# A change to a kernel

A Trainium2 kernel in raw Bass. Each change is traced through the code before it is run; then its result is given, and at the end why.

## The inputs

From the reference program:

~~~python
D_MODEL = 1024
BATCH = 1
SEQ = 512
DEPTH = 1
CHUNK = 64
EPS = 1e-6
NEG_INF = -1e30
ATT_HEADS = 8
ATT_HEAD_DIM = 64
ATT_WIDTH = ATT_HEADS * ATT_HEAD_DIM
LEFT_CHUNKS = 8
BAND_CHUNKS = LEFT_CHUNKS + 1
BAND = BAND_CHUNKS * CHUNK
REL_MAX = 128
REL_BUCKETS = (CHUNK - 1) + REL_MAX + 1
SSM_WIDTH = D_MODEL - ATT_WIDTH
SSM_GROUP = 16
SSM_GROUPS = SSM_WIDTH // SSM_GROUP
SSM_STATE = 64
MIX_WIDTH = ATT_WIDTH + SSM_WIDTH
IN_WIDTH = 3 * ATT_WIDTH + SSM_WIDTH
MEM_LEN = 256
MEM_HEADS = 4
MEM_HEAD_DIM = D_MODEL // MEM_HEADS
PEER_HEADS = 8
PEER_KEYS = 128
PEER_EXPERTS = PEER_KEYS * PEER_KEYS
PEER_TOPK = 16
PEER_QDIM = 256
PEER_BLOCK = 128
DEPTH_2 = 2
Q_BLOCK = 128
ROPE_THETA = 10000.0
NORM_EPS = 1e-6
D_FF = 2816
DIFF_HEADS = 4
DIFF_HEAD_DIM = 64
DIFF_V_DIM = 2 * DIFF_HEAD_DIM
SB_HEADS = 8
SB_HEAD_DIM = 64
A_QK_WIDTH = 2 * DIFF_HEADS * DIFF_HEAD_DIM
A_V_WIDTH = DIFF_HEADS * DIFF_V_DIM
B_WIDTH = SB_HEADS * SB_HEAD_DIM
MLA_HEADS = 16
MLA_Q_RANK = 512
def setup_inputs(seed=0):
    out = dict(first_inputs(seed))
    for name, value in second_inputs(seed + 1).items():
        if name != "x":
            out[name + "_2"] = value
    return out
def setup_inputs(seed=0):
    import zlib
    import numpy as np
    out = dict(_drawn_inputs(seed))
    spreads = {}
    factors = {'att_q_g': 3.472,
     'att_k_g': 3.114,
     'ssm_lam_re': 8.0,
     'ssm_b_glu': 8.0,
     'att_out_g': 3.081,
     'ssm_out_g': 3.051,
     'norm_mem_g': 8.0,
     'norm_memkv_g': 8.0,
     'mem_q_g': 8.0,
     'mem_k_g': 8.0,
     'norm_peer_g': 2.921,
     'ffn_norm_2': 5.378,
     'mix_norm_2': 4.374,
     'diff_q_norm_2': 8.0,
     'diff_k_norm_2': 8.0,
     'diff_subln_2': 8.0,
     'mla_q_norm_2': 8.0,
     'mla_kv_norm_2': 8.0,
     'mla_qk_norm_q_2': 8.0,
     'mla_qk_norm_k_2': 8.0,
     'xm_norm_2': 8.0,
     'xm_mem_norm_2': 8.0,
     'xm_q_norm_2': 8.0,
     'xm_k_norm_2': 8.0}
    for name, (base, spread) in spreads.items():
        noise = np.random.default_rng([zlib.crc32(name.encode()), seed]).standard_normal(out[name].shape)
        drawn = base * np.exp(spread * noise) if base else spread * noise
        out[name] = jnp.asarray(drawn.astype(out[name].dtype))
    for name, factor in factors.items():
        out[name] = (out[name] * factor).astype(out[name].dtype)
    return out
~~~

## The kernel

This version passes the check below. Parts that the changes do not touch are left out, as marked.

~~~python
from contextlib import ExitStack, nullcontext
import concourse.bass as bass
from concourse import mybir
F32 = mybir.dt.float32
F32R = mybir.dt.float32r
U32 = mybir.dt.uint32
ALU = mybir.AluOpType
ACT = mybir.ActivationFunctionType
AXX = mybir.AxisListType.X
P = 128
SEQ = 512
TB = SEQ // P
DM = 1024
DC = DM // P
# ... lines 15 to 28 left out
ONES, WINDOW, IDENT, ROT64, ROT96, MINUS_TRI, LATER, IOTA = range(8)
# ... lines 30 to 33 left out
        self.sem = ctx.enter_context(nc.semaphore(name))
        self.base = 0
    def at(self, n):
        return self.base + n
    def close(self, n):
        self.base += n
class Following:
    def __init__(self, x, gain, high, low, split_at, rest_at, ready):
        self.x, self.gain, self.high, self.low = x, gain, high, low
        self.split_at, self.rest_at, self.ready = split_at, rest_at, ready
class After:
    def __init__(self, done, split, taken):
        self.done, self.split, self.taken = done, split, taken
    def bank_free(self, pe, b):
        if b in self.taken:
            pe.wait_ge(self.done.sem, self.done.at(self.taken[b]))
# ... lines 50 to 53 left out
def build(nc, pages_dram, mats_dram, cols_dram, x_dram, mem_dram, bias_dram, rope_dram, ssm_dram,
          lam_dram, keys_dram, vecs_dram, spread_dram, groups_dram, u_dram, y_dram, gate_dram, acts_dram, out, cols,
          n_pages):
    with ExitStack() as ctx:
# ... lines 58 to 78 left out
        newton = arena[:, 9472:10496].rearrange("p (a n) -> p a n", a=2)
        tokens = params[:, 480:512]
        def MH(k):
            return arena[:, 10496 + k * 512:11008 + k * 512]
        bank = [ctx.enter_context(nc.psum_tensor(f"bank{b}", [P, 512], F32)) for b in range(8)]
# ... lines 84 to 104 left out
        full = sig("full")
        free = sig("free")
# ... lines 107 to 111 left out
        masked_h = sig("masked_h")
        h_split = sig("h_split")
        made = sig("made")
# ... lines 115 to 122 left out
        rotated = sig("rotated")
# ... lines 124 to 141 left out
        def f32r(ap):
            return bass.AP(rounded[ap.tensor.name], ap.offset, ap.ap)
        def part_of(ap):
            return f32r(ap).bitcast(F32)
        def stream(sp, first, count, between=None):
# ... lines 147 to 151 left out
        def high_part(act, p):
            if p < page.total:
                act.wait_ge(slot_full[p % RING], 16 * (p // RING + 1))
                if p >= HIGHS:
                    act.wait_ge(page_used.sem, p - HIGHS + 2)
                nc.scalar.activation(f32r(page_high(p)), slot(p), ACT.Copy).then_inc(masked_pages.sem, 1)
# ... lines 158 to 171 left out
        def mat(i):
            return mats[:, i, :]
        def gcol(name, k=0):
            at = cols[name] + k
            return col[:, at:at + 1]
# ... lines 177 to 182 left out
        step, arg, turns, sin, cos, mag, mag8, den, zr, fr, fi, t0, t1, c2, s2, minus_fi = (v[:, j, :] for j in range(16))
# ... lines 184 to 198 left out
        with nc.Block() as block:
# ... lines 200 to 213 left out
            def _(act):
# ... lines 215 to 219 left out
                nc.scalar.activation(mag8, t0, ACT.Exp, scale=float(chunk)).then_inc(exped.sem, 1)
# ... lines 221 to 258 left out
        def turn_tables(link):
# ... lines 260 to 332 left out
            link.eng.sem_inc(tables_made.sem, 1)
# ... lines 334 to 372 left out
        def split_scaled(act, x, gain, high, nk, at_start=False, start=0):
            for k in range(start, nk):
# ... lines 375 to 378 left out
                nc.scalar.activation(f32r(high(k)), x(k), ACT.Identity,
                                     scale=gcol(gain, k)).then_inc(masked_h.sem, 1)
        def rest_scaled(dve, x, gain, high, low, nk, done=0, start=0):
            for k in range(start, nk):
                dve.wait_ge(masked_h.sem, masked_h.at(done + k + 1))
# ... lines 384 to 386 left out
        def sum_squares(dve, link, squares, nk, done=0):
            for k in range(1, nk):
                dve.wait_ge(squared.sem, squared.at(done + k + 1))
# ... lines 390 to 410 left out
        def project(src, high, nk, n, parts, by="act", norms=None, split=True, squares=None, early=2, keep=None,
                    fetch=None, at_start=False, beside=None, budget=5.2, also=None, product=None, between_pages=None, gelu=None, gated=None, within=None,
                    following=None, after=None):
            first = page.start
            counts = [(p[1] * nk + 7) // 8 if p[0] == "features" else nk // 2 for p in parts]
            count = sum(counts)
# ... lines 417 to 419 left out
            uses = sum(p[1] * (ns if p[0] == "features" else 1) for p in parts)
# ... lines 421 to 423 left out
            def blocks():
                use, start = 0, first
# ... lines 426 to 435 left out
            with (nc.Block() if within is None else nullcontext(within)) as block:
# ... lines 437 to 451 left out
                def _(pe):
# ... lines 453 to 455 left out
                    def between(use, end=False):
                        while waiting and (use >= early or end):
                            kind, j = waiting.pop(0)
                            x, gain, width, k0, k1, rms = norms[j]
# ... lines 460 to 471 left out
                    use, start = 0, first
                    for part, c in zip(parts, counts):
                        if part[0] == "features":
                            tiles = part[1] * nk
                            for b in range(part[1]):
                                for j, (k0, k1) in enumerate(segments):
                                    if use >= BANKS:
                                        pe.wait_ge(free.sem, free.at(use - BANKS + 1))
# ... lines 480 to 499 left out
                        else:
                            tb = part[1]
                            for k in range(nk):
# ... lines 503 to 508 left out
                                for t in range(tb):
                                    if k == 0 and use + t >= BANKS:
                                        pe.wait_ge(free.sem, free.at(use + t - BANKS + 1))
# ... lines 512 to 514 left out
                                    out = bank[(use + t) % BANKS][:, 0:512]
                                    w_high, w_low = page_high(p)[:, cut], slot(p)[:, cut]
                                    low_last = nc.tensor.matmul(out, f32r(high(k)[:, tk]), f32r(w_low),
                                                                start=(k == 0), stop=False)
                                    nc.tensor.matmul(out, f32r(src(k)[:, tk]), f32r(w_high), start=False, stop=False)
                                    last = nc.tensor.matmul(out, f32r(high(k)[:, tk]), f32r(w_high), start=False,
# ... lines 521 to 523 left out
                                    if k % 2 == 1 and t == tb - 1:
                                        low_last.then_inc(page_used.sem, 1)
                            use += tb
# ... lines 527 to 532 stand in the diff
                    if norms is not None:
                        for j, (x, gain, width, k0, k1, rms) in enumerate(norms):
                            if after is not None and after.split < k1:
                                act.wait_ge(after.done.sem, after.done.at(0))
                            split_scaled(act, x, gain, lambda k, k0=k0: high(k0 + k), k1 - k0, at_start,
                                         after.split if after is not None else 0)
                        high_part(act, done)
                        for j, (x, gain, width, k0, k1, rms) in enumerate(norms):
                            for k in range(k1 - k0):
# ... lines 542 to 559 stand in the diff
                            rows = gelu[0](k).rearrange("p (j c) -> p c j", j=chunk)
                            nc.scalar.activation(gelu[2](k).rearrange("p (c j) -> p c j", j=chunk), rows, ACT.Gelu)
                            nc.scalar.activation(f32r(high(k)).rearrange("p (c j) -> p c j", j=chunk), rows,
                                                 ACT.Gelu).then_inc(masked_h.sem, 1)
                    elif split:
                        for k in range(nk):
                            nc.scalar.activation(f32r(high(k)), src(k), ACT.Copy).then_inc(masked_h.sem, 1)
                    for use, part, b, j, need in blocks():
                        if also is not None and use == 5:
                            act.wait_ge(shifted.sem, shifted.at(1))
                            dots = params[:, 256:258]
                            nc.scalar.activation(dots, dots, ACT.Exp).then_inc(exped.sem, 1)
                        while done < min(need + 1, first + count - 1) + LEAD + 1 and done < first + count + LEAD:
# ... lines 573 to 582 stand in the diff
                            part[2](b, bank[use % BANKS][:, 0:m]).then_inc(free.sem, 1)
                @block.vector
                def _(dve):
# ... lines 586 to 593 left out
                    if norms is not None:
                        for j, (x, gain, width, k0, k1, rms) in enumerate(norms):
# ... lines 596 to 599 left out
                        for j, (x, gain, width, k0, k1, rms) in enumerate(norms):
# ... lines 601 to 603 left out
                            token_roots(link, tok(j), bank[7][:, 4 * j:4 * j + tb_all],
                                        width).then_inc(inverted.sem, 1)
                            if at_start:
                                some(4.0)
                    elif gelu is not None:
                        for k in range(nk):
                            if k == 0:
                                dve.wait_ge(y_in.sem, y_in.at(16 * 32))
                            nc.vector.tensor_tensor(gelu[0](k), gelu[0](k), gelu[1](k), ALU.add).then_inc(made.sem, 1)
                        for k in range(nk):
                            dve.wait_ge(masked_h.sem, masked_h.at(k + 1))
                            nc.vector.tensor_tensor(f32r(src(k)), gelu[2](k), part_of(high(k)),
                                                    ALU.subtract).then_inc(h_split.sem, 1)
                    elif split:
                        for k in range(nk):
                            dve.wait_ge(masked_h.sem, masked_h.at(k + 1))
                            nc.vector.tensor_tensor(f32r(src(k)), src(k), part_of(high(k)),
                                                    ALU.subtract).then_inc(h_split.sem, 1)
                    if norms is not None or by == "dve":
                        kept = 0
                        for use, part, b, j, need in blocks():
                            if following is not None:
                                for k in following.rest_at.get(use, ()):
                                    dve.wait_ge(masked_h.sem, masked_h.at(own + k + 1))
# ... lines 628 to 631 left out
                            if norms is not None:
# ... lines 633 to 641 left out
                                dve.wait_ge(full.sem, full.at(use + 1))
                                m = n if part[0] == "features" else 512
                                part[2](b, bank[use % BANKS][:, 0:m], r, link).then_inc(free.sem, 1)
                            else:
                                dve.wait_ge(full.sem, full.at(use + 1))
                                part[2](b, bank[use % BANKS][:, 0:n], link).then_inc(free.sem, 1)
                            if keep is not None and use >= 2 and kept < nk:
                                x, gain, rms = norms[0][0], norms[0][1], norms[0][5]
# ... lines 650 to 657 left out
                    if gated is not None:
                        for b in range(uses):
                            dve.wait_ge(free.sem, free.at(b + 1))
# ... lines 661 to 668 left out
            if gelu is not None:
                made.close(nk)
                y_in.close(16 * 32)
            full.close(uses)
            free.close(uses)
            if split:
                masked_h.close(nk)
                h_split.close(nk)
            if norms is not None:
                squared.close(nk)
# ... lines 679 to 685 stand in the diff
            rms = small[0:32, :]
            sums = bank[0 if taken is None else 7]
            mean = newton[0:32, 0, :]
            count = len(units)
            turns = (rope[3] if len(rope) > 3 else count) if rope is not None else 0
            long = [unit[0][0].shape[1] for unit in units]
            gains = list(dict.fromkeys(unit[2] for unit in units[0:turns]))
            gained = arena[:, 2048:2304].rearrange("p (g m) -> p g m", g=2)
            with (nc.Block() if within is None else nullcontext(within)) as block:
                @block.sync
                def _(sp):
                    sp.dma_start(spread[:, 0:count], spread_dram[:, 0:count]).then_inc(loaded.sem, 16)
                    if then is not None:
                        then(sp)
# ... lines 700 to 705 stand in the diff
                        if taken is not None and taken[u] is not None:
                            act.wait_ge(free.sem, free.at(taken[u]))
                        for c, ch in enumerate(chunks):
                            last = nc.scalar.activation(sq[:, u % 2, c, 0:long[u]], ch, ACT.Square)
                        last.then_inc(squared.sem, 1)
                    act.wait_ge(summed.sem, summed.at(count))
                    if taken is not None:
                        act.wait_ge(free.sem, free.at(0))
                    nc.scalar.activation(rms, sums[0:32, :], ACT.Ln, bias=gcol("eps")[0:32],
                                         scale=1.0 / width).then_inc(act_step.sem, 1)
                    act.wait_ge(act_step.sem, act_step.at(1))
                    nc.scalar.activation(rms, rms, ACT.Exp, scale=-0.5).then_inc(rooted.sem, 1)
                @block.tensor
                def _(pe):
                    if within is not None and taken is None:
                        pe.wait_ge(made2.sem, made2.at(0))
                    def rotate(u):
                        if u == 0:
# ... lines 724 to 735 stand in the diff
                            last = nc.tensor.matmul(sums[0:32, 0:long[u]],
                                                    mats[:, window[0], window[1] + 30 - 2 * u:window[1] + 62 - 2 * u],
                                                    sq[:, u % 2, c, 0:long[u]], start=(u == 0 and c == 0),
# ... lines 739 to 746 stand in the diff
                        if u >= 3:
                            pe.wait_ge(weighed.sem, weighed.at(u - 2))
                        nc.tensor.matmul(bank[1 + u % 3][:, 0:long[u]], spread[:, u, :], small[:, 0:long[u]], start=True,
                                         stop=True).then_inc(full.sem, 1)
                @block.vector
                def _(dve):
                    link = Dve(dve, dve_step)
                    if taken is not None:
# ... lines 755 to 764 stand in the diff
                            dve.wait_ge(copied.sem, copied.at(u))
                            ins = nc.vector.tensor_tensor(ch, ch, rest[:, (u - 1) % 2, :], ALU.add)
                            if u == turns:
                                link(ins)
# ... lines 769 to 775 stand in the diff
                                                           op0=ALU.mult, op1=ALU.mult).then_inc(copied.sem, 1)
                    dve.wait_ge(act_step.sem, act_step.at(1))
                    nc.vector.tensor_scalar(mean, sums[0:32, :], 1.0 / width, EPS, ALU.mult, ALU.add)
                    dve.wait_ge(rooted.sem, rooted.at(1))
                    b = newton[0:32, 1, :]
# ... lines 781 to 785 left out
                    dve.sem_inc(inverted.sem, 1)
                    for u, (chunks, window, gain) in enumerate(units):
# ... lines 788 to 807 left out
        def attention(heads, nkeys, causal, bias=None, prob=None, turned_at=1536, table_at=5632):
            nb = nkeys // P
            units = [(h, qb) for h in range(len(heads)) for qb in range(TB)]
# ... lines 811 to 945 left out
        def paired_attention(heads, nkeys, prob, probT, bias=None, table=None):
            nb = nkeys // P
            units = [(2 * p + s, qb) for p in range(len(heads) // 2) for qb in range(TB) for s in range(2)]
# ... lines 949 to 959 left out
            with nc.Block() as block:
                if bias is not None:
# ... lines 962 to 970 left out
                    def _(pool):
                        for p in range(len(heads) // 2):
                            pool.wait_ge(drawn.sem, drawn.at(32 * (p + 1)))
                            for h in (2 * p, 2 * p + 1):
                                nc.gpsimd.memset(table[0:64, h % 4, 448:512], NEG).then_inc(made.sem, 1)
# ... lines 976 to 1018 left out
                def _(dve):
                    link = Dve(dve, dve_step)
                    def shift(u):
# ... lines 1022 to 1024 left out
                        if bias is not None:
                            if qb == 0 and h % 2 == 0:
                                dve.wait_ge(made.sem, made.at(h + 2))
# ... lines 1028 to 1100 left out
        def stick_breaking(heads, outs):
            units = [(2 * p + s, kb) for p in range(len(outs)) for kb in reversed(range(TB)) for s in range(2)]
# ... lines 1103 to 1112 left out
            with nc.Block() as block:
                @block.gpsimd
                def _(pool):
                    nc.gpsimd.memset(minus_ones, -1.0).then_inc(made.sem, 1)
                @block.tensor
                def _(pe):
                    pe.wait_ge(made.sem, made.at(1))
# ... lines 1120 to 1161 left out
                def _(act):
# ... lines 1163 to 1170 left out
                    def shrink(u):
# ... lines 1172 to 1174 left out
                        nc.scalar.activation(e[:, u % 4, s], e[:, u % 4, s], ACT.Exp,
                                             scale=-1.0).then_inc(turned.sem, 1)
                    def soften(u):
# ... lines 1178 to 1180 left out
                        nc.scalar.activation(e[:, u % 4, s], e[:, u % 4, s], ACT.Ln,
                                             bias=gcol("one")).then_inc(exped.sem, 1)
# ... lines 1183 to 1222 left out
        def swiglu(layer, half_, store=False, within=None, following=None, after=None):
# ... lines 1224 to 1238 left out
            with (nc.Block() if within is None else nullcontext(within)) as block:
# ... lines 1240 to 1298 left out
                def _(act):
# ... lines 1300 to 1307 left out
                    nc.scalar.activation(tok[1], bank[7][:, 0:TB], ACT.Sqrt, bias=gcol("eps"),
                                         scale=1.0 / DM).then_inc(rooted.sem, 1)
# ... lines 1310 to 1321 left out
                    if following is not None:
                        for k in range(DC - 1):
                            act.wait_ge(drawn.sem, drawn.at(k + 1))
                            nc.scalar.activation(f32r(following.high(k)), following.x(k), ACT.Identity,
                                                 scale=gcol(following.gain, k)).then_inc(masked_h.sem, 1)
# ... lines 1327 to 1385 left out
        def state_chunks(uT, block):
# ... lines 1387 to 1397 left out
            within = [arena[:, 10496 + 1024 * c:11520 + 1024 * c].rearrange("p (l n) -> p l n", l=chunk) for c in range(4)]
# ... lines 1399 to 1573 left out
        def peer():
# ... lines 1575 to 1617 left out
            def quads_of(r):
                done = [min(n_quads, max(0, n - gate_row) * n_quads // gate_rows) for n in (r, r + 1)]
                return range(*done)
            with nc.Block() as block:
# ... lines 1622 to 1624 left out
                def _(sp):
# ... lines 1626 to 1630 left out
                    for r in range(rows):
                        next_page(r)
                        sp.wait_ge(made.sem, made.at(r + 1))
                        sp.dma_start(acts_dram[r], kept[:, r % 2, :]).then_inc(act_kept[r % 2].sem, 16)
                        for q in quads_of(r):
                            if q % per_half == per_half - 1:
                                h = q // per_half
                                sp.wait_ge(free.sem, free.at(q + 1))
# ... lines 1639 to 1662 left out
                def _(pe):
# ... lines 1664 to 1675 left out
                    def gates(q):
# ... lines 1677 to 1682 left out
                        if q >= 4:
                            pe.wait_ge(free.sem, free.at(q - 3))
# ... lines 1685 to 1688 left out
                    for r in range(rows):
# ... lines 1690 to 1695 left out
                        if r >= 2:
                            pe.wait_ge(made.sem, made.at(r - 1))
# ... lines 1698 to 1705 left out
                    for r in range(rows):
# ... lines 1707 to 1709 left out
                        for d in range(DC):
                            cut = slice(d * P, d * P + P)
                            b = (d + 2) % 8
                            if r == 0:
                                if b == 2:
                                    pe.wait_ge(copied.sem, copied.at(TB))
                                if b == 4:
                                    pe.wait_ge(free.sem, free.at(n_quads))
                                if b == 0:
                                    pe.wait_ge(made.sem, made.at(rows))
# ... lines 1720 to 1725 left out
                def _(act):
                    def spread_gates(q):
# ... lines 1728 to 1731 left out
                        nc.scalar.activation(
                            wide[:, h % 2, :, k * quad:k * quad + quad].rearrange("p j t -> p t j"),
                            bank[4 + q % 4][:].rearrange("p (t j) -> p t j", t=quad), ACT.Copy).then_inc(free.sem, 1)
# ... lines 1735 to 1751 left out
                    for r in range(rows):
# ... lines 1753 to 1756 left out
                        nc.scalar.activation(kept[:, r % 2, :], bank[r % 2][:], ACT.Gelu).then_inc(made.sem, 1)
# ... lines 1758 to 1772 left out
                def _(dve):
# ... lines 1774 to 1780 left out
                    for t in range(TB):
# ... lines 1782 to 1789 left out
                        dve.sem_inc(passed.sem, 1)
# ... lines 1791 to 1869 left out
                    def round_row(r):
# ... lines 1871 to 1873 left out
                        masked(w_high[:, r % 3, :], raw[:, r % 3, :]).then_inc(masked_h.sem, 1)
                    def rest_row(r):
                        dve.wait_ge(masked_h.sem, masked_h.at(r + 1))
# ... lines 1877 to 1910 left out
        def X(k):
            return xT[:, k, :]
        def H(k):
# ... lines 1914 to 1918 left out
        def times(dst, factor=None):
            def scale(b, ps, r, link):
# ... lines 1921 to 1927 left out
        def normed(x, gain, width, nk, n=SEQ, rms=None):
            return [(x, gain, width, 0, nk, small[:, 0:n] if rms is None else rms)]
        def room(at, n=SEQ):
# ... lines 1931 to 1945 left out
        def rearranged(sp, i):
            if i == 1:
                sp.dma_start(qT[:, 4:8, :], ssm_dram).then_inc(ahead.sem, 16)
            if i == 5:
                sp.wait_ge(free.sem, free.at(4))
# ... lines 1951 to 1962 left out
        with nc.Block() as first_mixer:
# ... lines 1964 to 1969 left out
            head_norm([([Q(c)], PAIR, "att_q_g") for c in range(4)]
                      + [([K(c)], PAIR, "att_k_g") for c in range(4)], 64, at=(4096, 6144),
                      newton=hT[:, 4:6, :], then=lambda sp: load_rows(sp, 3), within=first_mixer)
        for b in range(4):
            y_kept[b].close(16)
        def banks_after(uses):
            return {use % BANKS: use + 1 - uses for use in range(uses)}
# ... lines 1977 to 1984 left out
        def always(act, k):
            if k == 0:
                act.wait_ge(free.sem, free.at(0))
# ... lines 1988 to 2018 left out
        with nc.Block() as mem_block:
            project(H, MH, DC, SEQ, [("features", 8, times(Q))], norms=normed(X, "norm_mem_g", DM, DC), squares=room(0),
                    within=mem_block)
            mem_q = [([Q(2 * h), Q(2 * h + 1)], ALL, "mem_q_g") for h in range(4)]
            head_norm(mem_q[0:1] + [([kT[:, 2 * h, 0:MEM], kT[:, 2 * h + 1, 0:MEM]], ALL, "mem_k_g") for h in range(4)]
                      + mem_q[1:4], 256, within=mem_block, taken=[-6] + [None] * 4 + [-4, -2, 0])
        attention([([Q(2 * h), Q(2 * h + 1)], [kT[:, 2 * h, 0:MEM], kT[:, 2 * h + 1, 0:MEM]],
                    lambda kb, h=h: [MV[:, h // 2, kb, (h % 2) * 256 + o * P:(h % 2) * 256 + o * P + P]
                                     for o in range(2)], None,
                    [H(2 * h), H(2 * h + 1)], True, True) for h in range(4)], MEM, False)
        with nc.Block() as to_peer:
            project(H, MH, DC, SEQ, [("features", DC, add_x)], by="dve", within=to_peer,
                    following=by_block(X, "norm_peer_g", room(0), room(4096)))
            project(room(4096), room(0), DC, SEQ, [("features", 16, times(Q))], norms=normed(X, "norm_peer_g", DM, DC),
                    within=to_peer, after=after_blocks,
                    squares=room(14592), keep=(H, room(14592)), fetch=(kT[:, 0:4, :].rearrange("p a (k n) -> p (a k) n", k=4), keys_dram))
# ... lines 2035 to 2041 stand in the diff
                        following=Following(rows, f"xm_mem_norm{layer}", memh, memn, {u: (u,) for u in range(DC)},
                                            {**{u: (u - 1,) for u in range(1, DC - 1)}, DC - 1: (DC - 2, DC - 1)},
                                            rows_fetched))
                project(memn, memh, DC, MEM, [("features", 4, times(lambda b: kT[:, b, 0:MEM])),
# ... lines 2046 to 2053 stand in the diff
                head_norm(cross_q[0:1] + [([kT[:, h, 0:MEM]], ALL, f"xm_k_norm{layer}") for h in range(4)]
                          + cross_q[1:4], 128, within=to_cross, taken=[-3] + [-4] * 4 + [-2, -1, 0])
            attention([([Q(h)], [kT[:, h, 0:MEM]], lambda kb, h=h: [MV[:, 0, kb, h * P:h * P + P]], None,
                        [Q(4 + h)], True, True) for h in range(4)], MEM, False)
        def cross_out(within, gain):
            project(lambda k: Q(4 + k), MH, 4, SEQ, [("features", DC, add_x)], by="dve", within=within,
                    following=by_block(X, gain, X_HIGH, H))
        X_HIGH = lambda k: arena[:, 14592 + 512 * k:15104 + 512 * k]
        def split_by_swiglu(gain, high):
            return Following(X, gain, high, H, None, None, None)
# ... lines 2064 to 2079 left out
        with nc.Block() as to_ab:
            swiglu(0, 0, within=to_ab, following=split_by_swiglu("mix_norm0", MH))
            project(H, MH, DC, SEQ, [("features", 4, times(Q)), ("features", 4, times(K)),
# ... lines 2083 to 2085 left out
                                     ("tokens", TB, times_token(lambda t: V4[:, 4 + t, :]))],
                norms=normed(X, "mix_norm0", DM, DC), squares=room(5632), beside=gap_of_two, within=to_ab, after=after_swiglu,
                fetch=(arena[:, 2560:3584].rearrange("p (a n) -> p a n", a=2), rope_dram[0]), also=vec)
# ... lines 2089 to 2095 stand in the diff
                for h in (2 * j, 2 * j + 1):
                    c = h if first else h + 4
                    diff.append(([pair(Q, c)], [pair(K, c)], lambda kb, h=h: [V4[:, kb, h * P:h * P + P]],
                                 None if first else lam_gap, [H(h)], first, not first, None))
        paired_attention(diff, SEQ, arena[:, 0:3072].rearrange("p (b n) -> p b n", b=6),
                         arena[:, 3072:11264].rearrange("p (b k q) -> p b k q", b=4, k=4))
        head_norm([([H(h)], ALL, "diff_subln") for h in range(4)], 128)
        stick_breaking([(pair(lambda c: Q(4 + c), h), pair(lambda c: K(4 + c), h),
                         lambda kb, h=h: V4[:, 4 + kb, h * 64:h * 64 + 64]) for h in range(8)],
                       [H(4 + c) for c in range(4)])
        cross(0, H, MH)
# ... lines 2107 to 2128 left out
        def turn_shared(link):
            link(nc.vector.tensor_scalar(scaled_kr, KR, gcol("mla_k_rope"), None, ALU.mult))
            link.eng.sem_inc(made.sem, 1)
# ... lines 2132 to 2140 left out
        def turn_product(pe):
            pe.wait_ge(made.sem, made.at(1))
            pe.wait_ge(inverted.sem, inverted.at(1))
            nc.tensor.matmul(bank[7][:], mat(ROT96), scaled_kr, start=True, stop=True).then_inc(rotated.sem, 1)
        cosT, sinT = H(6), H(7)
        project(H, MH, 4, SEQ, [("features", 16, times(Q))], norms=normed(CQ, "mla_q_norm", 512, 4), squares=room(0),
                fetch=(hT[:, 6:8, :], rope_dram[1]), beside=turn_shared, product=turn_product)
        made.close(1)
        rotated.close(1)
        for half_ in range(2):
            with nc.Block() as keys_block:
# ... lines 2152 to 2158 stand in the diff
                               [pair(mo, h)], True, True, mo(h // 2)) for h in range(8)], SEQ, hT[:, 0:4, :],
                             arena[:, 0:6144].rearrange("p (b k q) -> p b k q", b=3, k=4))
        cross(1, lambda k: MO[:, k, :], H)
        with nc.Block() as to_end:
            cross_out(to_end, "ffn_norm11")
            swiglu(1, 1, store=True, within=to_end, after=after_blocks)
        assert page.start == n_pages, (page.start, n_pages)
def _lay_out(a):
# ... lines 2167 to 2245 left out
    for r, (start, width, reps) in ((ROT64, (0, 64, 2)), (ROT96, (64, 32, 1))):
# ... lines 2247 to 2257 left out
    rope = np.zeros((2, P, 2, SEQ), np.float32)
    rope[:, :, 0] = 1
    for r, (start, width, reps) in ((0, (0, 64, 2)), (1, (64, 32, 1))):
# ... lines 2261 to 2302 left out
    both = lambda first, second: np.concatenate([first, second], 0).reshape(P, SEQ)
# ... lines 2304 to 2337 left out
~~~

## The check

Each version is built for the chip and then run in the instruction-level simulator with its race detector on. The run must end, and the outputs must be finite and agree with the reference within bounds. A version can fail by a data race, a semaphore race, a deadlock, NaN or inf, wrong values, a read of memory that it has not written, or a refusal by the build. The simulator fills memory that was never written with NaN and refuses most reads of bytes that still belong to an earlier tile.

## Change 1, to the kernel above

~~~diff
--- before.py
+++ after.py
@@ -527,6 +527,11 @@
                             between(use - 1)
                         start += c
                     between(use, True)
+                def split_following(act, use):
+                    for k in following.split_at.get(use, ()):
+                        following.ready(act, k)
+                        nc.scalar.activation(f32r(following.high(k)), following.x(k), ACT.Identity,
+                                             scale=gcol(following.gain, k)).then_inc(masked_h.sem, 1)
                 @block.scalar
                 def _(act):
                     done = first + LEAD
@@ -542,18 +547,22 @@
                                 nc.scalar.activation(squares(k0 + k), x(k), ACT.Square).then_inc(squared.sem, 1)
                         if count >= 2:
                             high_part(act, done + 1)
-                        if after is not None and count >= 3:
+                        if after is not None:
                             high_part(act, done + 2)
+                        if following is not None and -1 in following.split_at:
+                            split_following(act, -1)
                         for j, (x, gain, width, k0, k1, rms) in enumerate(norms):
                             act.wait_ge(summed.sem, summed.at(ns))
                             nc.scalar.activation(tok(j)[1], bank[7][:, 4 * j:4 * j + tb_all], ACT.Sqrt, bias=gcol("eps"),
                                                  scale=1.0 / width).then_inc(rooted.sem, 1)
-                        if after is None and count >= 3:
+                        if after is not None:
+                            high_part(act, done + 3)
+                        elif count >= 3:
                             high_part(act, done + 2)
                         for j, (x, gain, width, k0, k1, rms) in enumerate(norms):
                             act.wait_ge(sent.sem, sent.at(j + 1))
                             nc.scalar.activation(rms, bank[6][:, 0:n], ACT.Copy).then_inc(scaled.sem, 1)
-                        done += min(count, 3)
+                        done += 4 if after is not None else min(count, 3)
                     elif gelu is not None:
                         for k in range(nk):
                             act.wait_ge(made.sem, made.at(k + 1))
@@ -573,10 +582,7 @@
                             high_part(act, done)
                             done += 1
                         if following is not None:
-                            for k in following.split_at.get(use, ()):
-                                following.ready(act, k)
-                                nc.scalar.activation(f32r(following.high(k)), following.x(k), ACT.Identity,
-                                                     scale=gcol(following.gain, k)).then_inc(masked_h.sem, 1)
+                            split_following(act, use)
                         if norms is None and by == "act":
                             act.wait_ge(full.sem, full.at(use + 1))
                             m = n if part[0] == "features" else 512
@@ -679,7 +685,7 @@
                 for s in (paired, summed, rooted, inverted, sent, scaled):
                     s.close(ns)
             page.start += count
-        def head_norm(units, width, rope=None, at=(0, 3584), newton=newton, then=None, within=None, taken=None):
+        def head_norm(units, width, rope=None, at=(0, 3584), newton=newton, then=None, within=None, taken=None, uses=None):
             sq = arena[:, at[0]:at[0] + 2048].rearrange("p (b c n) -> p b c n", b=2, c=2)
             spread = arena[:, at[1]:at[1] + 2048].rearrange("p (u f) -> p u f", u=16)
             rest = arena[:, 5632:6656].rearrange("p (b n) -> p b n", b=2)
@@ -700,6 +706,10 @@
                 @block.scalar
                 def _(act):
                     nc.scalar.preload_act_table_set("natural_log_exp_and_others")
+                    for i, gain in enumerate(gains):
+                        last = nc.scalar.activation(gained[:, i, :], mat(rope[0]), ACT.Identity, scale=gcol(gain))
+                    if turns:
+                        last.then_inc(made.sem, 1)
                     for u, (chunks, window, gain) in enumerate(units):
                         if u >= 2:
                             act.wait_ge(summed.sem, summed.at(u - 1))
@@ -724,12 +734,10 @@
                             pe.wait_ge(made.sem, made.at(1))
                         if u >= 3:
                             pe.wait_ge(turned.sem, turned.at(u - 2))
-                        if taken[u] is not None:
-                            pe.wait_ge(free.sem, free.at(taken[u]))
-                        nc.tensor.matmul(bank[4 + u % 3][:], gained[:, gains.index(units[u][2]), :], units[u][0][0],
+                        elif u >= 1:
+                            pe.wait_ge(free.sem, free.at(banks_after(uses)[3 + u]))
+                        nc.tensor.matmul(bank[4 + (u + 2) % 3][:], gained[:, gains.index(units[u][2]), :], units[u][0][0],
                                          start=True, stop=True).then_inc(rotated.sem, 1)
-                    for u in range(min(3, turns)):
-                        rotate(u)
                     for u, (chunks, window, gain) in enumerate(units):
                         pe.wait_ge(squared.sem, squared.at(u + 1))
                         for c in range(len(chunks)):
@@ -739,8 +747,10 @@
                                                     stop=(u == count - 1 and c == len(chunks) - 1),
                                                     skip_group_check=True)
                         last.then_inc(summed.sem, 1)
-                        if u + 3 < turns:
-                            rotate(u + 3)
+                        if 1 <= u <= turns:
+                            rotate(u - 1)
+                    if turns == count:
+                        rotate(count - 1)
                     pe.wait_ge(loaded.sem, loaded.at(16))
                     pe.wait_ge(inverted.sem, inverted.at(1))
                     for u in range(count):
@@ -755,10 +765,6 @@
                         dve.wait_ge(free.sem, free.at(0))
                     for r in range(32, P, 32):
                         nc.vector.memset(small[r:r + 32, :], 0.0)
-                    for i, gain in enumerate(gains):
-                        link(nc.vector.tensor_scalar(gained[:, i, :], mat(rope[0]), gcol(gain), None, ALU.mult))
-                    if turns:
-                        dve.sem_inc(made.sem, 1)
                     for u in range(turns + 1 if turns else 0):
                         if u >= 1:
                             ch = units[u - 1][0][0]
@@ -769,7 +775,7 @@
                         if u < turns:
                             ch = units[u][0][0]
                             dve.wait_ge(rotated.sem, rotated.at(u + 1))
-                            nc.vector.tensor_tensor(rest[:, u % 2, :], bank[4 + u % 3][:], rope[2],
+                            nc.vector.tensor_tensor(rest[:, u % 2, :], bank[4 + (u + 2) % 3][:], rope[2],
                                                     ALU.mult).then_inc(turned.sem, 1)
                             dve.wait_ge(squared.sem, squared.at(u + 1))
                             nc.vector.scalar_tensor_tensor(out=ch, in0=ch, scalar=gcol(units[u][2]), in1=rope[1],
@@ -2035,7 +2041,6 @@
         peer()
         def cross(layer, src, high):
             rows = lambda k: mem_rows[:, k, :]
-            twos = {u: (2 * u, 2 * u + 1) for u in range(4)}
             with nc.Block() as to_cross:
                 project(src, high, DC, SEQ, [("features", DC, add_x)], by="dve", fetch=(mem_rows, mem_dram[1]),
                         within=to_cross,
@@ -2046,8 +2051,8 @@
                                               ("tokens", 2, times_token(lambda t: MV[:, 0, t, :]))],
                         norms=normed(rows, f"xm_mem_norm{layer}", DM, DC, MEM),
                         squares=room(4096, MEM), early=2, within=to_cross, after=After(free, DC, banks_after(DC)),
-                        following=Following(X, f"xm_norm{layer}", MH, H, twos,
-                                            {u + 1: two for u, two in twos.items()}, always))
+                        following=Following(X, f"xm_norm{layer}", MH, H, {-1: range(DC)},
+                                            {0: range(DC)}, always))
                 project(H, MH, DC, SEQ, [("features", 4, times(Q))], norms=normed(X, f"xm_norm{layer}", DM, DC),
                         squares=lambda k: qT[:, 8 + k, :], early=1, within=to_cross, after=After(free, DC, banks_after(6)))
                 cross_q = [([Q(h)], ALL, f"xm_q_norm{layer}") for h in range(4)]
@@ -2089,7 +2094,7 @@
             cosT, sinT = arena[:, 2560:3072], arena[:, 3072:3584]
             head_norm([([Q(c)], PAIR, "diff_q_norm") for c in range(4)]
                       + [([K(c)], PAIR, "diff_k_norm") for c in range(4)], 64,
-                      rope=(ROT64, cosT, sinT), within=to_ab, taken=[u + 1 - 24 for u in range(8)])
+                      rope=(ROT64, cosT, sinT), within=to_ab, taken=[u + 1 - 24 for u in range(8)], uses=24)
         diff = []
         for j in range(2):
             for first in (True, False):
@@ -2152,7 +2157,7 @@
                 project(latent, latent_high, 2, SEQ, [("features", 8, add_shared)], by="dve", split=False, within=keys_block)
                 head_norm([([Q(8 * half_ + h)], ALL, "mla_qk_norm_q") for h in range(8)]
                           + [([MK(h)], SHARED, "mla_qk_norm_k") for h in range(8)], 96,
-                          rope=(ROT96, cosT, sinT, 8), within=keys_block, taken=[None] * 8 + [u + 1 - 8 for u in range(8)])
+                          rope=(ROT96, cosT, sinT, 8), within=keys_block, taken=[None] * 8 + [u + 1 - 8 for u in range(8)], uses=8)
             mo = lambda c, half_=half_: MO[:, 4 * half_ + c, :]
             paired_attention([([Q(8 * half_ + h)], [MK(h)],
                                lambda kb, h=h, f=half_: [MLV[:, f, kb, h * 64:h * 64 + 64]], None,
~~~

### Trace

**Step 1, the hunks in order.**
- `split_following` in `project`: the old inline body moved to a helper (Activation queue, `masked_h`, `following.high`).
- Norm branch on Activation: `high_part(done + 2)` whenever `after` is set, a new call for key -1, `high_part(done + 3)` after the Sqrt, and `done += 4`. Touches `masked_pages`, `page_used` and page slots.
- Block loop: calls the helper.
- `head_norm`: new `uses`. `gained` (arena 2048:2304) is written by Activation, which increments `made`.
- PE: `rotate` loses its `taken` wait, gains a `banks_after(uses)` wait, uses bank `4 + (u + 2) % 3`, and runs after unit sums.
- DVE: `gained` writes and the `made` increment removed, and the bank index changed.
- `cross`: `twos` removed, with split at -1 and rests at use 0.
- Two calls pass `uses=24` and `uses=8`.

**Step 2, page counts.** The printed projects with `after` have 16 pages (to_peer), 8 (memory: 4 + 8//2) and 4 (cross Q); to_ab has more. With count 4, `done` after the branch is `first + LEAD + 4`, exactly the bound `first + count + LEAD`. No page is done twice or skipped, so `masked_pages` still rises one per page in order.

**Step 3, can the earlier `high_part(done + 3)` block for ever?** It waits for the slot's load and for `page_used >= p - HIGHS + 2`. LEAD, HIGHS and RING are in left-out lines. Relative to the call already made at `done + 2`, it needs PE one page further. PE stands at most at the broadcast, which needs the DVE's roots, which need `rooted`; the Sqrt is issued before the new call. After that PE can go on without `scaled` until `use >= BANKS`, where `free` is needed. A features use consumes one page at nk = 8. The old `done + 2` call sat before the Sqrt, so its page was reachable by PE before the sum. One page more is reachable after it.

**Step 4, split at -1 in the memory project.** Activation runs `following.ready(act, 0)`, which is `always`: `act.wait_ge(free.sem, free.at(0))`. At that point base includes the first project's 8 frees, so all `add_x` evacuations are done. The first project is `by="dve"`; its pages were all prepared by Activation's earlier loop and its following splits are already issued. The DVE therefore reaches 8 frees without Activation, and no cycle forms.

**Step 5, does writing MH(2..7) and H early overwrite a reader?** In `cross(0, H, MH)` the last readers of both are the first project's matmuls, finished by `free.at(0)`. In `cross(1, MO, H)` H is likewise finished. Could `memh` or `memn` overlap MH? They are filled during the first project of cross 0, while PE reads H and MH, so they lie apart. X is final by then.

**Step 6, `masked_h` counts.** The memory project makes no own split (`after.split` = 8), and counts at(1..8) come from the previous following. The eight new increments are at(9..16). The DVE at use 0 waits `masked_h.at(own + k + 1)`; `own` is set in left-out lines and is unchanged. All eight splits precede the Sqrt, so the DVE waits for nothing later. Rests 0..7 increment `h_split` eight times, as before. The third project starts with `after.split` = 8. The count holds.

**Step 7, None dictionaries.** `-1 in following.split_at` would raise for `split_by_swiglu`, but that object goes only to `swiglu`. The sole project with both norms and `following` is the memory one.

**Step 8, `gained` on Activation.** Calls without rope have `turns` = 0, `gains` empty, and no use of `last`. With rope there are 2 gains in to_ab and 1 in the keys block. The operands are fp32 SBUF with a [P,1] scale, a form `split_scaled` already uses. The ScalarE page of the Trainium skill names identity among cheap functions present in the sets. Activation is strict FIFO, so `made` on the last write covers the first; PE waits `made.at(1)` at u = 0.

**Step 9, who else owns 2048:2304 now that the `free.at(0)` wait no longer precedes the write?** In the keys block, `paired_attention` overwrites arena 0:6144 in half 0, yet `latent`, `latent_high` and the shared key are read again in half 1; none can live there. In to_ab the project reads H and MH (10496 up), squares start at 5632 and the rope fetch at 2560. The swiglu is long over. Temporaries of `add_shared` and `gap_of_two` are in left-out lines; this remains a small doubt.

**Step 10, rotation banks.** u = 0, 1, 2, 3 give banks 6, 4, 5, 6. For u = 1 the key is 4, for u = 2 it is 5. With 24 uses: bank 4 last held use 22, value -1; bank 5 use 23, value 0. With 8 uses: bank 4 use 4, -3; bank 5 use 5, -2. All are exact. The DVE reads the same index. `banks_after` is defined after the first `head_norm` call, but that call has no rope, so the name is bound when needed.

**Step 11, bank 6 at u = 0.** In to_ab it held the broadcast that Activation copied to `rms`. `rotate(0)` now runs at loop u = 1, after PE waits `squared.at(2)`, which Activation issues after that copy. In the keys block the project has no norms and uses banks 0..5. Bank 6 at u = 3 waits `turned.at(1)`, the read of u = 0. Ordered.

**Step 12, the removed `taken[u]` wait.** Was it what ordered the read of Q(u)? `rotate(u-1)` follows `squared.at(u + 1)`; Activation waits `free.at(taken[u])` before squaring unit u, and earlier for u-1. In the keys block the first eight units are older data. The wait is replaced transitively.

**Step 13, trips.** to_ab: rotate 0..6 at u = 1..7, and `rotate(7)` after the loop. Keys: rotate 0..7 at u = 1..8; `turns == count` is false. The middle trip `rotate(4)` at u = 5 waits `turned.at(2)`, whose `rotated.at(2)` was issued at u = 2. Activation needs only `summed.at(u - 1)` and, where `taken[u]` is set, `free.at(taken[u])`. The DVE rewrites `ch` after both `rotated.at(u + 1)` and `squared.at(u + 1)`. No ring of waits forms.

**Step 14, forecast.** No fault follows from the printed lines. The riskiest new access is the first rotation into bank 6 without a `free` wait of its own, closed by `pe.wait_ge(squared.sem, squared.at(u + 1))` at u = 1. Residual risk lies in hidden arena users and page constants. The version is expected to pass.

Verdict before the run: it passes the check (chance of passing: 86 in 100).

### Result

The version passed the check. It also gave the right result on a Trainium2 chip.

## Why change 1 passed

A near version failed with a data race:

~~~text
PsumBankConflict: PSUM bank conflict (core 0): DVE READ(bank4) and the earlier PE WRITE(bank4) both use PSUM bank 4, partitions 0-31, and nothing orders them: the earlier instruction is PE instruction #11067 and engine DVE is only synchronized with PE instructions through #11061.
Prior Instruction I-22564 :  PE Matmult wait:S[free]>=209 out=[dt.float32@bank4_set:[[512, 128], [1, 512]]] in=[dt.float32@qT_set:[[8192, 128], [1, 512]], dt.float32@arena_set+2048:[[18688, 128], [1, 128]]] start_tensor_calc=True stop_tensor_calc=True tile_size=(128, 128) tile_position=(0, 0)  update:S[rotated]++1
[cut]
~~~

From that version to this one (the hunks that bear on the fault; 6 others are left out):

~~~diff
--- before.py
+++ after.py
@@ -680,5 +686,5 @@
                     s.close(ns)
             page.start += count
-        def head_norm(units, width, rope=None, at=(0, 3584), newton=newton, then=None, within=None, taken=None):
+        def head_norm(units, width, rope=None, at=(0, 3584), newton=newton, then=None, within=None, taken=None, uses=None):
             sq = arena[:, at[0]:at[0] + 2048].rearrange("p (b c n) -> p b c n", b=2, c=2)
             spread = arena[:, at[1]:at[1] + 2048].rearrange("p (u f) -> p u f", u=16)
@@ -729,7 +735,7 @@
                         if u >= 3:
                             pe.wait_ge(turned.sem, turned.at(u - 2))
-                        if taken[u] is not None:
-                            pe.wait_ge(free.sem, free.at(taken[u]))
-                        nc.tensor.matmul(bank[4 + u % 3][:], gained[:, gains.index(units[u][2]), :], units[u][0][0],
+                        elif u >= 1:
+                            pe.wait_ge(free.sem, free.at(banks_after(uses)[3 + u]))
+                        nc.tensor.matmul(bank[4 + (u + 2) % 3][:], gained[:, gains.index(units[u][2]), :], units[u][0][0],
                                          start=True, stop=True).then_inc(rotated.sem, 1)
                     for u, (chunks, window, gain) in enumerate(units):
@@ -770,5 +776,5 @@
                             ch = units[u][0][0]
                             dve.wait_ge(rotated.sem, rotated.at(u + 1))
-                            nc.vector.tensor_tensor(rest[:, u % 2, :], bank[4 + u % 3][:], rope[2],
+                            nc.vector.tensor_tensor(rest[:, u % 2, :], bank[4 + (u + 2) % 3][:], rope[2],
                                                     ALU.mult).then_inc(turned.sem, 1)
                             dve.wait_ge(squared.sem, squared.at(u + 1))
@@ -2090,5 +2095,5 @@
             head_norm([([Q(c)], PAIR, "diff_q_norm") for c in range(4)]
                       + [([K(c)], PAIR, "diff_k_norm") for c in range(4)], 64,
-                      rope=(ROT64, cosT, sinT), within=to_ab, taken=[u + 1 - 24 for u in range(8)])
+                      rope=(ROT64, cosT, sinT), within=to_ab, taken=[u + 1 - 24 for u in range(8)], uses=24)
         diff = []
         for j in range(2):
~~~

The delicate place is the first rotations of `head_norm` in `to_ab`. In the passing kernel before, the DVE made `gained` and incremented `made` only after `dve.wait_ge(free.sem, free.at(0))`, so `made.at(1)` also meant that every projection bank had been read. Moving `gained` to Activation drops that.

The near version kept `4 + u % 3` and `free.at(taken[u])`. For u = 0 that is `free.at(-23)`, the message's `free>=209` (base 232): Q(0) is evacuated, but bank 4 is not free. With six banks, use 22 still occupies it until `free.at(-1)`, 231. The message names the matmul from Q(0) and arena+2048 into bank 4. The DVE read is likely the evacuation of use 22, since the rotation's own read waits on `rotated`.

Here u = 0 goes to bank 6. Its `rms` copy precedes the squares on Activation's FIFO queue, and PE passes `squared.at(2)` first. u = 1 takes bank 4 after `pe.wait_ge(free.sem, free.at(banks_after(uses)[3 + u]))`, value -1. u = 2 takes bank 5 after value 0, and later rotations wait on `turned`.

The deciding rule, from the PSUM page and the message: two engines on one bank and quadrant need a semaphore order.

The trace in hindsight. The forecast was right. Steps 10 to 12 decided it, with the real bank owners: banks 6, 4, 5, 6 for u = 0 to 3; last uses 22 and 23 of 24 give -1 and 0; uses 4 and 5 of 8 give -3 and -2. The recount agrees. 

Step 9 saw the lost `free.at(0)` order, but only for `gained`; steps 10 and 11 cover the banks. Step 3 rested on unseen page constants and a loose reachability argument, step 6 on the unseen `own`, step 7 on unprinted calls, and step 9 on hidden arena users. The check passing settles these for the simulator; the separate chip run gave the right result.

To carry over. When setup work moves to another engine, list what its semaphore also implied, here that all projection banks had been read. Then check each PSUM bank's first new write against that bank's last use, not against the readiness of the operand.
